# A change to a kernel

A Trainium2 kernel in Tile. Each change is traced through the code before it is run; then its result is given, and at the end why.

## The inputs

From the reference program:

~~~python
D_MODEL = 1024
BATCH = 1
SEQ = 1024
DEPTH = 2
GRID_W = 64
CTX_LEN = 256
N_MIXERS = 2
N_LRU_LAYERS = (DEPTH + 1) // 2
N_ATTN_LAYERS = DEPTH // 2
LRU_WIDTH = D_MODEL
LRU_BLOCKS = 8
LRU_BLOCK_W = LRU_WIDTH // LRU_BLOCKS
CONV_W = 4
LRU_C = 8.0
HEAD_DIM = 128
N_HEADS = D_MODEL // HEAD_DIM
N_KV_HEADS = 2
GROUP = N_HEADS // N_KV_HEADS
WINDOW = 128
QBLOCK = 128
QKV_WIDTH = (N_HEADS + 2 * N_KV_HEADS) * HEAD_DIM
ROPE_BASE = 10000.0
N_EXPERTS = 16
EXPERT_FF = 1024
CAPACITY_FACTOR = 2
NORM_EPS = 1e-6
NEG_INF = -1e30
kernel_name = "hybrid_rglru_swa_ecmoe_diffusion"
_drawn_inputs = setup_inputs
def setup_inputs(seed: int = 0) -> dict:
    key = jax.random.key(seed)
    ks = jax.random.split(key, 24)
    f32 = jnp.float32
    nrm = lambda k, shape, s: jax.random.normal(k, shape, f32) * s
    u = jax.random.uniform(ks[12], (N_LRU_LAYERS, 2, LRU_WIDTH), f32, minval=0.9, maxval=0.999)
    p = u ** (1.0 / LRU_C)
    lru_lambda = jnp.log(p) - jnp.log1p(-p)
    return {
        "x": nrm(ks[0], (BATCH, SEQ, D_MODEL), 1.0),
        "c": nrm(ks[1], (BATCH, D_MODEL), 1.0),
        "ctx": nrm(ks[2], (BATCH, CTX_LEN, D_MODEL), 1.0),
        "c_ctx": nrm(ks[3], (D_MODEL,), 1.0),
        "ada_w": nrm(ks[4], (DEPTH, D_MODEL, 6 * D_MODEL), 0.5 * D_MODEL ** -0.5),
        "ada_b": nrm(ks[5], (DEPTH, 6 * D_MODEL), 0.02),
        "norm1_g": 1.0 + nrm(ks[6], (DEPTH, D_MODEL), 0.02),
        "norm2_g": 1.0 + nrm(ks[7], (DEPTH, D_MODEL), 0.02),
        "lru_w_in": nrm(ks[8], (N_LRU_LAYERS, D_MODEL, 2 * LRU_WIDTH), D_MODEL ** -0.5),
        "lru_conv_w": nrm(ks[9], (N_LRU_LAYERS, CONV_W, LRU_WIDTH), CONV_W ** -0.5),
        "lru_conv_b": nrm(ks[10], (N_LRU_LAYERS, LRU_WIDTH), 0.02),
        "lru_gate_w": nrm(ks[11], (N_LRU_LAYERS, 2, LRU_BLOCKS, LRU_BLOCK_W, 2 * LRU_BLOCK_W), LRU_BLOCK_W ** -0.5),
        "lru_gate_b": nrm(ks[13], (N_LRU_LAYERS, 2, LRU_BLOCKS, 2 * LRU_BLOCK_W), 0.02),
        "lru_lambda": lru_lambda,
        "lru_w_out": nrm(ks[14], (N_LRU_LAYERS, LRU_WIDTH, D_MODEL), LRU_WIDTH ** -0.5),
        "attn_w_qkv": nrm(ks[15], (N_ATTN_LAYERS, D_MODEL, QKV_WIDTH), D_MODEL ** -0.5),
        "attn_sink": nrm(ks[16], (N_ATTN_LAYERS, N_HEADS), 0.5),
        "attn_w_o": nrm(ks[17], (N_ATTN_LAYERS, N_HEADS * HEAD_DIM, D_MODEL), (N_HEADS * HEAD_DIM) ** -0.5),
        "moe_router": nrm(ks[18], (DEPTH, D_MODEL, N_EXPERTS), D_MODEL ** -0.5),
        "moe_w_gate": nrm(ks[19], (DEPTH, N_EXPERTS, D_MODEL, EXPERT_FF), D_MODEL ** -0.5),
        "moe_w_up": nrm(ks[20], (DEPTH, N_EXPERTS, D_MODEL, EXPERT_FF), D_MODEL ** -0.5),
        "moe_w_down": nrm(ks[21], (DEPTH, N_EXPERTS, EXPERT_FF, D_MODEL), EXPERT_FF ** -0.5),
        "final_g": 1.0 + nrm(ks[22], (D_MODEL,), 0.02),
    }
def setup_inputs(seed=0):
    import zlib
    import numpy as np
    out = dict(_drawn_inputs(seed))
    spreads = {}
    factors = {'norm1_g': 4.123, 'norm2_g': 7.689, 'lru_gate_b': 8.0, 'attn_sink': 8.0, 'final_g': 2.856}
    for name, (base, spread) in spreads.items():
        noise = np.random.default_rng([zlib.crc32(name.encode()), seed]).standard_normal(out[name].shape)
        drawn = base * np.exp(spread * noise) if base else spread * noise
        out[name] = __import__('jax').numpy.asarray(drawn.astype(out[name].dtype))
    for name, factor in factors.items():
        out[name] = (out[name] * factor).astype(out[name].dtype)
    return out
~~~

## The kernel

This version passes the check below. Parts that the changes do not touch are left out, as marked.

~~~python
import math
from contextlib import ExitStack
import numpy as np
import concourse.bass as bass
import concourse.tile as tile
from concourse import mybir
from concourse._compat import with_exitstack
F32 = mybir.dt.float32
F32R = mybir.dt.float32r
BF16 = mybir.dt.bfloat16
I32 = mybir.dt.int32
AF = mybir.ActivationFunctionType
# ... lines 13 to 17 left out
D = 1024
# ... lines 19 to 29 left out
A_AT = (2, 3, 5)
X_AT = (3, 4, 5)
class Stream:
# ... lines 33 to 40 left out
    def add_pool(self, pool, bufs, upto=1 << 30, tag="raw"):
        self.pools.append([pool, bufs, [], upto, tag])
    def drop_pool(self, pool):
        self.pools = [p for p in self.pools if p[0] is not pool]
# ... lines 45 to 67 left out
    def done(self, i):
        for p in self.pools:
            if i in p[2]:
                p[2].remove(i)
        self.done_n.add(i)
        self.fill()
# ... lines 74 to 76 left out
    def tile(self, shape, dt, name=None, tag=None, bufs=4):
        n = self.n[tag] = self.n.get(tag, -1) + 1
        k = n % 4 == 3
        return self.pools[k].tile(shape, dt, name=name, tag=tag, bufs=1 if k else 3)
class Parts:
    def __init__(self, tc, es, name, groups, **kw):
        self.of = {}
# ... lines 84 to 88 left out
    def tile(self, shape, dt, name=None, tag=None, **kw):
        return self.of.get(tag, self.last).tile(shape, dt, name=name, tag=tag or name, **kw)
@with_exitstack
def hybrid_kernel(ctx: ExitStack, tc: tile.TileContext, I, out, dbg=None, stop=None):
    nc = tc.nc
    dbg = dbg or {}
    PE, ACT, DVE, POOL = nc.tensor, nc.scalar, nc.vector, nc.gpsimd
# ... lines 96 to 107 left out
    def const(name, shape, dt=F32, src=None, pool=cst, q=None):
        t = pool.tile(shape, dt, name=name, tag=name)
        (q or POOL).dma_start(t, src if src is not None else I[name])
        return t
    st = Stream(nc)
    raw0 = ctx.enter_context(tc.tile_pool(name="raw0", bufs=4))
    st.add_pool(raw0, 4)
    ids = {}
    def plan(key, aps):
        ids[key] = ids.get(key, []) + list(range(len(st.src), len(st.src) + len(aps)))
        st.src.extend(aps)
    def plan_ada(l, u, upto=4):
        plan(("ada", l, u), [I["ada_w"][l, u, c] for c in range(len(ids.get(("ada", l, u), [])), upto)])
# ... lines 121 to 151 left out
    def plan_moe(l):
        for m, e in moe_order():
            plan(("moe", l, e, m), [I["moe_w"][l, e, m, c] for c in range(4)])
# ... lines 155 to 188 left out
    st.limit = 1
# ... lines 190 to 192 left out
    st.limit = None
# ... lines 194 to 203 left out
    slots = {"l": late("slotl", [P, P, KT], BF16), "c": late("slotc", [P, P, 2], BF16)}
# ... lines 205 to 209 left out
    def ada_steps(l, u, psum, tag, bufs=2):
        ps = psum.tile([P, 512], F32, name=f"ada{l}_{u}", tag=tag, bufs=bufs)
        bias = ada_bias.pop((l, u), None)
        if bias is None:
            bias = cst.tile([P, 2, 256], F32, name="adab", tag="adab", bufs=1)
            ACT.dma_start(bias, I["ada_b"][l, u])
        for c, i in enumerate(ids[("ada", l, u)]):
# ... lines 217 to 223 left out
            st.done(i)
# ... lines 225 to 229 left out
        if (l, u) not in ((0, 0), (0, 1)):
            for row in range(2):
                POOL.dma_start(RT[l, u][row].rearrange("(j n) -> j n", j=4), r[row:P:32])
# ... lines 233 to 240 left out
    def load_row(pool, name, l, u, row, tag=None):
        t = pool.tile([P, D], F32, name=name, tag=tag or name)
        POOL.dma_start(t, RT[l, u][row].partition_broadcast(P))
        return t
    route_c = {}
    def route_load(l):
        rt = cst.tile([P, KT, 32], F32, name=f"router{l}", tag="router")
        POOL.dma_start(rt, I["router"][l])
        cols = cst.tile([P, 2, 2, KT], F32, name=f"rcol{l}", tag="rcol")
        for row in range(2 if l == 0 else 1):
            for k, u in ((0, 4), (1, 3)):
                POOL.dma_start(cols[:, row, k], RT[l, u][row].rearrange("(k p) -> p k", p=P))
# ... lines 253 to 275 left out
    def x_tile(i):
        return st.get(ids[("x", i // 2)][0])[:, (i % 2) * D:(i % 2 + 1) * D]
# ... lines 278 to 284 left out
    def x_turn(i):
# ... lines 286 to 292 left out
        if i % 2:
            st.done(ids[("x", i // 2)][0])
    CH = [(0, 256), (256, 768), (768, 1280)]
    W = {}
    def win_split(b, half):
        i = ids[("win", b)][0]
# ... lines 299 to 303 left out
        if half:
            st.done(i)
    def proj(ps, w, kts, chunks=(0, 1, 2)):
        h, l = w
        for kt in kts:
# ... lines 309 to 319 left out
    def mod_cols(half):
# ... lines 321 to 325 left out
        k0 = half * 4
        g = g1c[:, k0:k0 + 4].rearrange("p (j s) -> p s j", s=2)
        for row in (1, 0):
            DVE.scalar_tensor_tensor(Acol[:, row, k0:k0 + 4].rearrange("p (j s) -> p s j", s=2), v[:, :, 2:4, row],
                                     1.0, g, op0=OP.add, op1=OP.mult)
            DVE.tensor_copy(Bcol[:, row, k0:k0 + 4].rearrange("p (j s) -> p s j", s=2), v[:, :, 0:2, row])
    def mod(kts, n):
# ... lines 333 to 335 left out
        for k, kt in enumerate(kts + [None, None]):
            if kt is not None:
# ... lines 338 to 349 left out
        def tile(*_, **__):
            return psY[:, 2]
# ... lines 352 to 378 left out
    POOL.dma_start(b01, I["ada_b"][0, 1])
# ... lines 380 to 517 left out
    def chain_end(b):
# ... lines 519 to 522 left out
        if b < L:
            POOL.dma_start(ZT[0][b], y)
# ... lines 525 to 527 left out
    def z_load(n):
# ... lines 529 to 531 left out
        POOL.dma_start(z[:, 0:nz], ZT[0][0:nz, :, c:c + P].rearrange("b p t -> p b t"))
# ... lines 533 to 550 left out
    for b in range(L):
# ... lines 552 to 556 left out
        if b == L - 1:
            st.limit = ids[("wo", 0)][3]
# ... lines 559 to 591 left out
    def out_setup(l, tiles, zpool, get_w, last=None):
        o = Out()
        o.l, o.tiles, o.get_w, o.zpool, o.last = l, tiles, get_w, zpool, last
        o.nz = [NB if last is None else L if kd == "l" else L - 1 for kd, _, _ in tiles]
# ... lines 596 to 618 left out
        for kt in range(KT):
# ... lines 620 to 623 left out
    def out_load(o, n):
# ... lines 625 to 628 left out
        POOL.dma_start(z[:, 0:o.nz[n]], ZT[o.l][0:o.nz[n], :, c:c + P].rearrange("b p t -> p b t"))
        o.z[n] = z
    def out_xload(o, n):
# ... lines 632 to 635 left out
        POOL.dma_start(o.x[n], o.xsrc[kd](i))
# ... lines 637 to 646 left out
        o.seen.update((n, kt) for kt in kts)
# ... lines 648 to 651 left out
        for kt in kts:
# ... lines 653 to 655 left out
    def out_residual(o, n):
# ... lines 657 to 661 left out
        POOL.dma_start((XC if kd == "c" else XR[o.l])[i * P:(i + 1) * P], x)
        o.h2[n] = h
    def out_norm(o, n):
# ... lines 665 to 671 left out
        POOL.dma_start((HC if kd == "c" else HL[o.l])[i * P:(i + 1) * P], h)
# ... lines 673 to 731 left out
    def out_last(o, fill):
# ... lines 733 to 740 left out
        POOL.dma_start(XR[o.l][i * P:(i + 1) * P], x)
# ... lines 742 to 758 left out
        def finish(c):
            DVE.tensor_tensor(h[:, c], h[:, c], o.rows[kd, "B"][:, c], OP.add)
            if c.stop == D:
                POOL.dma_start(HL[o.l][i * P:(i + 1) * P], h)
        o.wait, o.fill = [lambda c=c: finish(c) for c in halves], fill
    def softmax(o, kd, t0, t1, aff=None):
        logits = o.logits[kd][:, t0:t1]
        n = t1 - t0
        if aff is None:
# ... lines 768 to 887 left out
    def moe_split(l):
# ... lines 889 to 891 left out
        def upto(k):
            while todo and todo[-1][0] <= k:
                kk, (m, e, c) = todo.pop()
                i = ids[("moe", l, e, m)][c]
# ... lines 896 to 901 left out
                if l == 1:
                    st.done(i)
        return {v: k for k, v in enumerate(order)}, sp, upto
    def moe(l, has_ctx, tail, rawx=None, ms=None):
        es2 = ExitStack()
        if l == 1:
            rawy1 = es2.enter_context(tc.tile_pool(name="rawy1", bufs=2))
            st.add_pool(rawy1, 2, ids[("moe", 1, NE - 1, 2)][-1] + 1)
            st.fill(lambda t: ACT.activation(t[:, 0:1], epst, AF.Copy))
        p = Parts(tc, es2, f"mp{l}", ("xgc yc sg a", "xgl ohc ah al yl", ""))
        ps = Parts(tc, es2, f"mps{l}", ("acc", "tp", "accc") if has_ctx else ("acc", "tp"), space=PSUM)
        early = rawx is not None
        if not early:
            rawx = es2.enter_context(tc.tile_pool(name="rawx0", bufs=RAWX[l]))
# ... lines 916 to 922 left out
                pool, tag = (cst, "adab") if kd == "l" else (p, "ohc")
                o = pool.tile([P, P, T[kd]], BF16, name="oh" + kd, tag=tag, bufs=1)
                DVE.tensor_tensor(o, slots[kd], tk[kd][0][:, e][:, None, :].to_broadcast([P, P, T[kd]]), OP.is_equal)
                oh[kd, e] = o
        def meta_b(e):
            for kd in kds:
                pt = ps.tile([P, 512], F32, name="mt", tag="tp", bufs=2)
                o = oh[kd, e]
                for i in range(T[kd]):
                    PE.matmul(pt[:, 0:5], o[:, :, i], tk[kd][1][:, i, e], start=(i == 0), stop=(i == T[kd] - 1))
                m = p.tile([P, 5], F32, name="m" + kd, tag="m" + kd, bufs=3)
                DVE.tensor_copy(m, pt[:, 0:5])
                ix = p.tile([P, 1], I32, name="ix" + kd, tag="ix" + kd, bufs=6)
                if kd == "c":
                    DVE.scalar_tensor_tensor(m[:, 0:1], m[:, 0:1], 128.0, m[:, 1:2], op0=OP.mult, op1=OP.add)
                    DVE.scalar_tensor_tensor(ix, m[:, 0:1], 4.0, quarter, op0=OP.mult, op1=OP.add)
                else:
                    DVE.scalar_tensor_tensor(ix, m[:, 0:1], 128.0, m[:, 1:2], op0=OP.mult, op1=OP.add)
                w = D if kd == "l" else 256
                t = p.tile([P, w], F32, name="xg" + kd, tag="xg" + kd, bufs=3 - l)
                POOL.indirect_dma_start(out=t, out_offset=None, in_=rowsrc[kd],
                                        in_offset=bass.IndirectOffsetOnAxis(ap=ix[:, :1], axis=0))
                xg[kd, e] = t
                g = p.tile([P, 1], F32, name="g" + kd, tag="g" + kd, bufs=6)
                DVE.tensor_tensor(g, m[:, 2:3], m[:, 3:4], OP.add)
                DVE.tensor_tensor(g, g, m[:, 4:5], OP.add)
                if kd == "c":
                    ix, g = p.tile([64, 1], I32, name="iy", tag="iyc", bufs=6), g[0:64]
                    DVE.scalar_tensor_tensor(ix, m[0:64, 0:1], 2.0, quarter[0:64], op0=OP.mult, op1=OP.add)
                meta[kd, e] = (ix, g)
        def to_stationary(src, nm, bufs):
            h = p.tile([P, KT, P], F32R, name=nm + "h", tag=nm + "h", bufs=bufs)
            lo = p.tile([P, KT, P], F32R, name=nm + "l", tag=nm + "l", bufs=bufs)
            def half(hh):
                tp = transpose4(ps, src, hh * 512, "tp")
                split(h[:, 4 * hh:4 * hh + 4], lo[:, 4 * hh:4 * hh + 4], v4(tp))
            return (h, lo), [lambda: half(0), lambda: half(1)]
        def to_stationary_c(src, nm, n):
            m, w = KT // n, 32 * n
            tp = ps.tile([P, 512], F32, name="tpc", tag="tp", bufs=2)
            for q in range(m):
                PE.transpose(tp[:, q * w:(q + 1) * w], src[:, q * P:(q + 1) * P], ident[0:w, 0:w])
            o = p.tile([P, m, w], F32, name=nm + "c", tag=nm + "c", bufs=2)
            ACT.activation(o, tp[:, 0:256].rearrange("p (a b) -> p a b", a=m), AF.Copy)
            return [o[:, kt % m, 32 * (kt // m):32 * (kt // m) + 32] for kt in range(KT)]
        def joined(t, accc):
            ACT.activation(t, accc[64:128], AF.Copy)
            DVE.tensor_tensor(t, t, accc[0:64], OP.add)
        def prep_x(e):
            X["l", e], steps = to_stationary(xg.pop(("l", e)), "x", 2)
            if has_ctx:
                def c_():
                    X["c", e] = to_stationary_c(xg.pop(("c", e)), "x", 4)
                steps.append(c_)
            return steps
        def prep_a(e, nm="a"):
            Act["l", e], steps = to_stationary(Act["l", e], nm, 1 if nm == "a" else 2)
            if has_ctx:
                def c_():
                    Act["c", e] = to_stationary_c(Act["c", e], "a", 2)
                steps.append(c_)
            return steps
        pos_in, sp, split_upto = ms or moe_split(l)
        AHEAD = 3 if l == 0 else 2
        def matrix(m, e, side, side_c, hooks, after_ctx=None):
            acc = ps.tile([P, D], F32, name="acc", tag="acc", bufs=2)
            accc = ps.tile([P, 512], F32, name="accc", tag="accc", bufs=2) if has_ctx else None
            k0 = pos_in[m, e, 0]
            def ctx_mm(c):
                i = ids[("moe", l, e, m)][c]
                w = st.get(i)
                for j in range(4):
                    r, n = j // 2, j % 2
                    PE.matmul(accc[32 * j:32 * j + 32], side_c[2 * c + r], w[:, r * D + n * 512:r * D + (n + 1) * 512],
                              start=c == 0, stop=c == 3)
                if not (after_ctx and c == 3):
                    st.done(i)
            dead = []
            if after_ctx:
                split_upto(k0 + AHEAD - 1)
# ... lines 1003 to 1014 stand in the diff
                    ctx_mm(kt // 2)
                if kt % 2:
                    dead.append(k)
                if kt == KT - 1:
                    for k2 in dead:
                        sp.pop(k2)
                for f in hooks.get(kt, ()):
                    f()
            return acc, accc
        def gate_mm(e, hooks):
            a, ac = matrix(0, e, X["l", e], X.get(("c", e)), hooks)
            sg = p.tile([P, D], F32, name="sg", tag="sg", bufs=1)
            ACT.activation(sg, a, AF.Silu)
            SG["l", e] = sg
            if has_ctx:
                sc_ = p.tile([64, 512], F32, name="sgc", tag="sgc", bufs=1)
                joined(sc_, ac)
                ACT.activation(sc_, sc_, AF.Silu)
                SG["c", e] = sc_
        def up_mm(e, hooks):
            u, uc = matrix(1, e, X.pop(("l", e)), X.pop(("c", e), None), hooks)
            a = p.tile([P, D], F32, name="a", tag="a", bufs=1)
            DVE.tensor_tensor(a, SG.pop(("l", e)), u, OP.mult)
            Act["l", e] = a
            if has_ctx:
                a = p.tile([64, 512], F32, name="acx", tag="acx", bufs=1)
                joined(a, uc)
                DVE.tensor_tensor(a, SG.pop(("c", e)), a, OP.mult)
                Act["c", e] = a
        def put(kd, e, src):
            row = g2row if kd == "l" else g2c
            t = p.tile([P, D] if kd == "l" else [64, 512], F32, name="y" + kd, tag="y" + kd,
                       bufs=2 if kd == "l" and l == 0 else 1)
            ix, g = meta.pop((kd, e))
            if kd == "c":
                joined(t, src)
                src = t
            DVE.scalar_tensor_tensor(t, src, g, row, op0=OP.mult, op1=OP.mult)
            POOL.indirect_dma_start(out=rowdst[kd], out_offset=bass.IndirectOffsetOnAxis(ap=ix[:, :1], axis=0), in_=t,
                                    in_offset=None, compute_op=OP.add)
        def down_mm(e, hooks, after_ctx=None, use=None):
            y, yc = matrix(2, e, Act.pop(("l", e)), Act.pop(("c", e), None), hooks, after_ctx)
            if use:
                return use(y)
            if has_ctx and not after_ctx:
                put("c", e, yc)
            put("l", e, y)
        run = lambda fs: [f() for f in fs]
        def place_at(at, fs):
            r = {}
            for k, f in zip(at, fs):
                r.setdefault(k, []).append(f)
            return r
        meta_a(0)
        meta_b(0)
        meta_a(1)
        split_upto(2 if early else 0)
        run(prep_x(0))
        if not early:
            st.add_pool(rawx, RAWX[l], ids[("moe", l, NE - 1, 2)][-1] + 1)
            st.fill(first_word)
        split_upto(1)
        meta_b(1)
        meta_a(2)
        g2row = load_row(p, "g2row", l, 5, 0)
        g2row1[0] = g2row
        if has_ctx:
            g2c = p.tile([64, 512], F32, name="g2c")
            for j in range(2):
                POOL.dma_start(g2c[32 * j:32 * j + 32], RT[l, 5][1, j * 512:(j + 1) * 512].partition_broadcast(32))
        gate_mm(0, {6: [lambda: meta_b(2)]})
        up_mm(0, place_at(X_AT, prep_x(1)))
        for e in range(NE - 1):
            if e == 4 and l == 0:
                arow["A"] = load_row(xap, "arA", 1, 1, 0)
                arow["B"] = load_row(xap, "arB", 1, 0, 0)
            hooks = place_at(A_AT, prep_a(e))
            if e + 3 < NE:
                hooks.setdefault(1, []).append(lambda: meta_a(e + 3))
                hooks.setdefault(6, []).append(lambda: meta_b(e + 3))
            if e + 2 == NE:
                t_end = tail(p, ps, down_mm, joined if has_ctx else None, meta, oh, (g2row, g2c) if has_ctx else None)
            gate_mm(e + 1, hooks)
# ... lines 1098 to 1107 left out
    def wo_split0(c):
        i = ids[("wo", 0)][c]
        split(woH[:, 2 * c:2 * c + 2], woL[:, 2 * c:2 * c + 2], st.get(i).rearrange("p (a b) -> p a b", a=2))
        st.done(i)
    st.limit = None
# ... lines 1113 to 1128 left out
    def split2(n):
# ... lines 1130 to 1132 left out
        return lambda: POOL.tensor_tensor(z2[1], z[:, 0:L], z2[0].bitcast(F32), OP.subtract)
# ... lines 1134 to 1140 left out
    for c in cols:
        f, y = last["t", 0], last["y"]
        for d in range(2):
# ... lines 1144 to 1146 left out
            seed = 0.0 if c is cols[0] else i[:, 0:1] if d else i[:, CTX - 1:CTX]
# ... lines 1148 to 1151 left out
        if c is cols[0]:
# ... lines 1153 to 1156 left out
    st.done("y")
    if "zt" in dbg:
        POOL.dma_start(ZT[0][L], z7[:, 0:NTOK])
        POOL.dma_start(dbg["zt"], ZT[0])
# ... lines 1161 to 1165 left out
    i_x = ids[("xc",)][0]
# ... lines 1167 to 1175 left out
    out_prod(o0, 0, [L])
    out_prod(o0, 1, [L])
    out_prod(o0, 2, range(L))
    for n in range(2):
        out_residual(o0, n)
    for n in range(2):
        out_norm(o0, n)
    out_rows(o0, "l")
    between = {1: [(0, 0)], 2: [(0, 1)], 3: [(1, 0)], 4: [(1, 1), (0, 2)], 6: [(1, 2)]}
    for kt in range(L):
        out_prod(o0, 3, [kt])
        for n, stage in between.get(kt, ()):
            out_route(o0, n, stage)
        if kt == 4:
            out_zsplit(o0, 4)
    out_prod(o0, 2, [L])
    ctx_choice = topk_steps(o0, "c", 2, 32)
    def side0(n, kt):
        if n == 3 and kt == 0:
            st.done(i_x)
        if n == 3 and kt == 3:
            out_router(o0, "l")
        if n >= 4 and kt in (3, 5):
            next(ctx_choice, None)
    out_run(o0, 3, side0)
    for _ in ctx_choice:
        pass
    out_last(o0, ada_steps(*LAST_FILL, o0.ps, "acc1", 1))
    topk_run(o0)
    o0.es.close()
    es_x.close()
    for nm, src in (("x1l", XR[0]), ("x1c", XC), ("h2l", HL[0]), ("h2c", HC)):
        if nm in dbg:
            POOL.dma_start(dbg[nm], src)
    if "posl" in dbg:
        for nm in ("l", "c"):
            t = moep.tile([P, KT if nm == "l" else 2, 16], F32, name="dbgp" + nm)
            DVE.tensor_copy(t, tk[nm][0].rearrange("p e t -> p t e"))
            POOL.dma_start(dbg["pos" + nm], t)
    if stop in (1, 2):
        return
    wspA = ctx.enter_context(tc.tile_pool(name="wspA", bufs=1))
    wspB = ctx.enter_context(tc.tile_pool(name="wspB", bufs=1))
    wspl = Ring(wspA, wspB)
    wq = {}
    def wq_split(c, pool, nb, halves=(0, 1)):
        for hf in halves:
            i = ids[("qkv",)][2 * c + hf]
            h = pool.tile([P, 4, 512], F32R, name=f"wqh{c}{hf}", tag="wh", bufs=nb)
            lo = pool.tile([P, 4, 512], F32R, name=f"wql{c}{hf}", tag="wl", bufs=nb)
            split(h, lo, st.get(i).rearrange("p (a b) -> p a b", a=4))
            st.done(i)
            wq[c, hf] = (h, lo)
    def ln(p, x, junk, rowA, rowB):
        ss = p.tile([P, 1], F32, name="ss", tag="ss", bufs=3)
        ACT.activation(junk, x, AF.Square, accum_out=ss)
        r = rstd_of(p, ss)
        DVE.scalar_tensor_tensor(x, x, r, rowA, op0=OP.mult, op1=OP.mult)
        DVE.tensor_tensor(x, x, rowB, OP.add)
    def qkv_prod(u, hl, c):
        for kt in range(KT):
            wh, wl = wq[c, kt // 4]
            mm3(u, hl[0][:, kt], hl[1][:, kt], wh[:, kt % 4], wl[:, kt % 4], 512, kt == 0, kt == KT - 1)
    def k_turn(ps, k):
        tp = ps.tile([P, 512], F32, name="tpk", tag="tp", bufs=2)
        for g in range(2):
            PE.transpose(tp[:, g * P:(g + 1) * P], k[:, g * P:(g + 1) * P], ident)
        return tp
    def k_store(p, ps, k, t):
        tp = k_turn(ps, k)
        kT = p.tile([P, 2, P], F32, name="kT", tag="xc", bufs=2)
        ACT.activation(kT, tp[:, 0:256].rearrange("p (a b) -> p a b", a=2), AF.Copy)
        POOL.dma_start(KD[t], kT)
    hx, hs, us, kq, arow = {}, {}, {}, {}, {}
    def a_load(n):
        hx[n] = xap.tile([P, D], F32, name="xa", tag="xa", bufs=2)
        POOL.dma_start(hx[n], XR[0][n * P:(n + 1) * P])
    def tail0(p, ps, down_mm, joined, meta, oh, rows):
        X, row, back_c = {}, {}, {}
        for k, u in (("A", 1), ("B", 0)):
# ... lines 1256 to 1261 stand in the diff
            tp = ps.tile([P, 512], F32, name="to", tag="tp", bufs=2)
            for i in range(2):
# ... lines 1264 to 1271 stand in the diff
            g = meta.pop(("c", NE - 1))[1]
            for j in range(2):
                q = slice(32 * j, 32 * j + 32)
                DVE.scalar_tensor_tensor(back_c["y"][q, j * 512:(j + 1) * 512], t[q], g[q], rows[1][q], op0=OP.mult,
                                         op1=OP.mult)
            ACT.activation(warm, epst, AF.Sqrt)
        def add(i):
            for a in (0, 512):
                d = ps.tile([P, 512], F32, name="accc", tag="accc", bufs=2)
                PE.matmul(d, back_c["oh"][:, i], back_c["y"][:, a:a + 512], start=True, stop=True)
                DVE.tensor_tensor(X[i][:, a:a + 512], X[i][:, a:a + 512], d, OP.add)
        def norm(i):
            junk = p.tile([P, D], F32, name="junk", tag="a")
            ln(p, X[i], junk, row["A"], row["B"])
        def more(n):
            st.limit = ids[("qkv",)][n]
            st.fill(first_word)
        hl = []
        def turn(i):
            h = p.tile([P, KT, P], F32R, name="xh", tag="xh", bufs=2)
            lo = p.tile([P, KT, P], F32R, name="xl", tag="xl", bufs=2)
            for hh in range(2):
                tp = transpose4(ps, X[i], hh * 512, "tp")
# ... lines 1295 to 1306 stand in the diff
            wq_split(1, wspl, 4)
            st.limit = ids[("wo", 1)][0]
            st.fill(first_word)
            for n in range(2):
                ln(p, hx[n], p.tile([P, D], F32, name="junk", tag="a"), arow["A"], arow["B"])
            us = []
            for i in range(2):
                u = ps.tile([P, 512], F32, name="ukv", tag="acc", bufs=2)
                qkv_prod(u, hl[i], 0)
                us.append(u)
                k = p.tile([P, 256], F32, name="kc", tag="xgc", bufs=3)
                ACT.activation(k, u[:, 0:256], AF.Copy)
                v = p.tile([P, 256], F32, name="vc", tag="ac", bufs=2)
                ACT.activation(v, u[:, 256:512], AF.Copy)
                POOL.dma_start(VD[i], v)
                us[i] = k
            for i in range(2):
                k_store(p, ps, us[i], i)
        return t_end
    es_a = ExitStack()
    xap = es_a.enter_context(tc.tile_pool(name="xap", bufs=1))
    st.limit = ids[("qkv",)][1]
    moe(0, True, tail0)
    for nm, src in (("x2l", XR[0]), ("x2c", XC)):
        if nm in dbg:
            POOL.dma_start(dbg[nm], src)
    if stop == 3:
        es_a.close()
        return
    es5 = ExitStack()
    pk = es_a.enter_context(tc.tile_pool(name="pk", bufs=1))
    kH = pk.tile([P, 2, NTOK], F32R, name="kH")
    kL = pk.tile([P, 2, NTOK], F32R, name="kL")
    p = Parts(tc, es5, "pa", ("hah hal cs", "wh", "junk qt qro kro rt vst kr"))
    ps = Parts(tc, es5, "pas", ("u0 u1", "u2", "tp"), space=PSUM)
    def a_norm(n):
        junk = p.tile([P, D], BF16, name="junk", tag="junk")
        ln(p, hx[n], junk, arow["A"], arow["B"])
    def a_turn(n):
        h = p.tile([P, KT, P], F32R, name="hah", tag="hah", bufs=2)
        lo = p.tile([P, KT, P], F32R, name="hal", tag="hal", bufs=2)
        x = hx.pop(n)
        for hh in range(2):
            tp = transpose4(ps, x, hh * 512, "tp")
            split(h[:, 4 * hh:4 * hh + 4], lo[:, 4 * hh:4 * hh + 4], v4(tp))
        hs[n] = (h, lo)
    def a_prod(n, c):
        u = ps.tile([P, 512], F32, name=f"u{c}", tag=f"u{c}", bufs=2)
        qkv_prod(u, hs[n], c)
        us[n, c] = u
    def rope(dst, src, nh, cs):
        v = lambda a: a.rearrange("p (h d) -> p h d", d=HD)
        t = p.tile([P, 512], F32, name="rt", tag="rt", bufs=1)[:, 0:nh * HD]
        sw = src.rearrange("p (g s f) -> p g s f", s=2, f=32)[:, :, ::-1]
        sn = cs[:, 1].rearrange("p (r s f) -> p r s f", r=2, s=2)
        DVE.tensor_tensor(v(dst), v(src), cs[:, 0][:, None, :].to_broadcast([P, nh, HD]), OP.mult)
        for h in range(nh):
            DVE.tensor_tensor(t[:, h * HD:(h + 1) * HD].rearrange("p (r s f) -> p r s f", r=2, s=2),
                              sw[:, 2 * h:2 * h + 2], sn, OP.mult)
        DVE.tensor_tensor(dst, dst, t, OP.add)
    def a_kv(n):
        u0 = us.pop((n, 0))
        v = p.tile([P, 256], F32, name="vst", tag="vst", bufs=1)
        ACT.activation(v, u0[:, 256:512], AF.Copy)
        POOL.dma_start(VD[2 + n], v)
        k = p.tile([P, 256], F32, name="kro", tag="kro", bufs=1)
        cs = css.pop(n)
        rope(k, u0[:, 0:256], 2, cs)
        q = p.tile([P, D], F32, name="qro", tag="qro", bufs=1)
        kq[n] = (k, q, cs)
    def a_q(n, c):
        k, q, cs = kq[n]
        rope(q[:, (c - 1) * 512:c * 512], us.pop((n, c)), 4, cs)
    def k_split(t, src):
        a = t * P
        split(kH[:, :, a:a + P], kL[:, :, a:a + P], src.rearrange("p (g t) -> p g t", g=2))
    def a_store(n):
        k, q, _ = kq.pop(n)
        k_split(2 + n, k_turn(ps, k)[:, 0:256])
        qt = p.tile([P, NH, P], F32, name="qt", tag="qt", bufs=1)
# ... lines 1387 to 1389 left out
        POOL.dma_start(QT[n], qt)
    def kc_load():
        r = p.tile([P, 2, 256], F32, name="kr", tag="kr")
        POOL.dma_start(r, KD.rearrange("t p g k -> p t (g k)"))
        return r
    def wq2_split():
        for hf in range(2):
            i = ids[("qkv",)][4 + hf]
# ... lines 1398 to 1402 left out
        st.limit = None
        for hf in range(2):
            st.done(ids[("qkv",)][4 + hf])
    qs, qr, vr = {}, {}, {}
    def q_load(n):
        qr[n] = xap.tile([P, NH, P], F32, name="qr", tag="xa", bufs=2)
        POOL.dma_start(qr[n], QT[n])
# ... lines 1410 to 1415 left out
    def v_load(t0, n):
        r = wspl.tile([P, 8, 256], F32, name="vr", tag="wl", bufs=4)
        POOL.dma_start(r[:, 0:n], VD[t0:t0 + n].rearrange("t p d -> p t d"))
# ... lines 1419 to 1421 left out
    def cs_load(n):
        css[n] = p.tile([P, 2, HD], F32, name="cs", tag="cs", bufs=2)
        POOL.dma_start(css[n], I["rope"][n])
# ... lines 1425 to 1455 left out
    for hf in range(2):
        st.done(f"wql2{hf}")
    a_store(KT - 1)
    if "qt" in dbg:
        POOL.dma_start(dbg["qt"], QT)
# ... lines 1461 to 1552 left out
    def out_o(n, g):
        ot = v4(otw[:, g * 512:(g + 1) * 512])
        ACT.activation(ot, v4(po.pop((n, g))), AF.Copy)
        POOL.dma_start(ZT[1][4 * g:4 * g + 4, :, n * P:(n + 1) * P].rearrange("b p t -> p b t"), ot)
    wo1 = {}
    def wo_split1(c, k):
        i = ids[("wo", 1)][c]
# ... lines 1560 to 1562 left out
        if k:
            st.done(i)
# ... lines 1565 to 1618 left out
    if "zt1" in dbg:
        POOL.dma_start(dbg["zt1"], ZT[1])
# ... lines 1621 to 1627 left out
    i_z = ids[("z1",)][0]
# ... lines 1629 to 1633 left out
    st.limit = ids[("moe", 1, 0, 0)][0]
# ... lines 1635 to 1638 left out
    def side1(n, kt):
        if n == 0 and kt == 3:
            out_router(o1, "l")
            st.done(i_z)
# ... lines 1643 to 1645 left out
        if n == 1 and kt == 1:
            st.add_pool(rawx1, RAWX[1], ids[("moe", 1, NE - 1, 2)][-1] + 1)
        if 1 <= n <= 5 and kt in (1, 5):
            st.limit += 1
            st.fill(first_word)
            if n == 5:
                st.limit = ids[("fin",)][0]
        if n == KT - 1 and kt in (1, 3):
            ms1[2](kt // 2)
        if n == KT - 1 and kt == 7:
            for t in ("wh", "wl"):
                st.add_pool(wspB, 1, ids[("moe", 1, NE - 1, 2)][-1] + 1, t)
# ... lines 1658 to 1664 left out
    def tail1_end(p, ps, down_mm, meta, oh):
        e = NE - 1
        st.limit = None
# ... lines 1668 to 1671 left out
        ohT = p.tile([P, KT, P], F32R, name="ohT", tag="ah")
# ... lines 1673 to 1688 left out
        def norm_a(i):
            x = st.get(ids[("fin",)][i // 2])[:, (i % 2) * D:(i % 2 + 1) * D]
# ... lines 1691 to 1720 left out
    moe(1, False, tail1, rawx1, ms1)
# ... lines 1722 to 1775 left out
    same = (q[:, None] % 16) == (q[None, :] % 16)
# ... lines 1777 to 1811 left out
~~~

## The check

Each version is built for the chip and then run in the instruction-level simulator with its race detector on. The run must end, and the outputs must be finite and agree with the reference within bounds. A version can fail by a data race, a semaphore race, a deadlock, NaN or inf, wrong values, a read of memory that it has not written, or a refusal by the build. The simulator fills memory that was never written with NaN and refuses most reads of bytes that still belong to an earlier tile. Tile gives a tile its slot at its first write; tiles of one tag take their slots in the order in which the code first writes them, while other ready work may be reordered; a deadlock over slots is found when the kernel is built. The race detector takes semaphore waits and drains, with what follows from them, as order. Queue order serves between TensorE's matmuls and transposes, except in the row-tile case below; on another engine it does not order a compute instruction's write after an earlier compute instruction's read, whatever the distance. It also counts as data races, when nothing orders them, two engines on one PSUM bank and 32-partition quadrant, reads included; two matmuls from different row tiles of one tiling mode into one bank and quadrant; and two Pool instructions in which different Q7 cores both read or both write the same 16 partitions, the cores being counted from each operand's start partition. A wait on an engine's compute instruction covers its earlier compute instructions. Most reads of SBUF or PSUM bytes last written under another tensor's name are refused, padding included.

## Change 1, to the kernel above

~~~diff
--- before.py
+++ after.py
@@ -1003,12 +1003,12 @@
                 for c in range(4):
                     ctx_mm(c)
                 after_ctx(accc)
-                split_upto(k0 + AHEAD)
-                st.done(ids[("moe", l, e, m)][3])
             for kt in range(KT):
                 k = k0 + kt // 2
                 if kt % 2 == 0:
-                    split_upto(k + AHEAD)
+                    split_upto(k + AHEAD - (after_ctx is not None))
+                    if after_ctx and kt == 2:
+                        st.done(ids[("moe", l, e, m)][3])
                 h, lo = sp[k]
                 mm3(acc, side[0][:, kt], side[1][:, kt], h[:, kt % 2], lo[:, kt % 2], D, kt == 0, kt == KT - 1)
                 if has_ctx and not after_ctx and kt % 2:
@@ -1256,6 +1256,8 @@
             row[k] = p.tile([P, D], F32, name="cr" + k, tag="xgl", bufs=3)
             POOL.dma_start(row[k], RT[1, u][1].partition_broadcast(P))
         def back():
+            back_c["y"] = p.tile([64, D], F32, name="y2", tag="ah")
+            POOL.memset(back_c["y"], 0.0)
             for i, tag in enumerate(("sg", "xgl")):
                 X[i] = p.tile([P, D], F32, name="xc1", tag=tag, bufs=3 if i else 1)
                 POOL.dma_start(X[i], XC[i * P:(i + 1) * P])
@@ -1264,8 +1266,6 @@
                 PE.matmul(tp[0:64, i * P:(i + 1) * P], oh["c", NE - 1][:, 0:64, i], identb, start=True, stop=True)
             back_c["oh"] = p.tile([64, 2, P], F32, name="ohT", tag="ac", bufs=2)
             ACT.activation(back_c["oh"], tp[0:64, 0:256].rearrange("p (a b) -> p a b", a=2), AF.Copy)
-            back_c["y"] = p.tile([64, D], F32, name="y2", tag="ah")
-            POOL.memset(back_c["y"], 0.0)
         def t_ctx(yc):
             t = p.tile([64, 512], F32, name="yc", tag="acx")
             joined(t, yc)
@@ -1295,12 +1295,11 @@
                 split(h[:, 4 * hh:4 * hh + 4], lo[:, 4 * hh:4 * hh + 4], v4(tp))
             hl.append((h, lo))
         wq_ = lambda hf: wq_split(0, wspl, 4, (hf,))
-        hooks = {0: [lambda: more(4)], 1: [lambda: add(0), lambda: wq_(0)],
-                 3: [lambda: add(1), lambda: norm(0), lambda: wq_(1)], 7: [lambda: turn(0)]}
+        hooks = {1: [lambda: add(0)], 2: [lambda: more(4), lambda: add(1)], 3: [lambda: norm(0), lambda: wq_(0)],
+                 5: [lambda: turn(0)], 6: [lambda: norm(1)], 7: [lambda: wq_(1)]}
         def t_end():
             back()
             down_mm(NE - 1, hooks, t_ctx)
-            norm(1)
             turn(1)
             for n in range(2):
                 a_load(n)
~~~

### Trace

1. The hunks.
 - `matrix`: with `after_ctx`, the split of down chunk 3 and its `st.done` move from before the loop to kt = 2. This touches the `sp` tiles and the raw slots.
 - `back` (two hunks): the `y2` tile (`[64, D]` F32, tag `ah`) and its Pool `memset` move ahead of the `X[i]` loads.
 - `hooks`: `more(4)` goes from kt 0 to 2, `add(1)` from 3 to 2, `wq_(0)` from 1 to 3, `wq_(1)` from 3 to 7, `turn(0)` from 7 to 5, and `norm(1)` from after `down_mm` to 6. Tags: `accc`, `tp`, `xh`, `xl`, `a`, `ss`, `rstd`, `wh`, `wl`, raw.

2. Is every split written before its matmul? In layer 0 `AHEAD = 3`, and `split_upto(k0 + AHEAD - 1)` gives chunks k0..k0+2 before the context matmuls. At kt = 0, `split_upto(k + 3 - 1)` asks for k0+2, which adds nothing. At kt = 2, k = k0+1 and the request is k0+3, so chunk 3 is split. At kt = 4 and 6 the requests are k0+4 and k0+5, past the last matrix. `h, lo = sp[k]` first wants k0+3 at kt = 6, four trips after the split. For calls with `after_ctx` None, `(after_ctx is not None)` is 0, so those loops are as before.

3. Can chunk 3's raw bytes be replaced too soon? `ctx_mm(3)` skips its `done`: `if not (after_ctx and c == 3)`. The only other reader is the split at kt = 2, and `st.done(ids[("moe", l, e, m)][3])` follows it in the same trip. No reader is traced after the release, and it is called once, since kt == 2 occurs once. The raw slot is merely held longer.

4. Does the stream starve? `wq_(0)` at kt = 3 reads qkv[0] and `wq_(1)` at kt = 7 reads qkv[1]. Hooks run after the trip's matmuls, so at kt = 2 the order is split, `done`, then `more(4)`, which raises the limit and fills. By then all four down chunks are done, as they were when `more(4)` stood at kt = 0. Both reads follow the raised limit. The body of `fill` is left out; nothing printed makes the later fill offer fewer slots.

5. Could the split ring lock up? Lines 896 to 901 are left out, so whether `sp` shares the `wspl` tags is not shown. Taking the tighter case, sharing, with 192 layer-0 chunks numbered from 0: down chunks are 188 to 191, and `k = n % 4 == 3` sends 191 to the second pool. Tile 191 needs 187, which belongs to an earlier matrix. It is called at kt = 2, before 192 at kt = 3, so the numbering stands. Tile 192 needs 188, last read at kt = 1; 193 at kt = 7 needs 189, last read at kt = 3. Each slot's last reader is earlier in the PE order than the waiting split. In `wq_split(1, ...)`, 194 and 195 come after the loop. No cycle appears.

6. `y2` earlier: who holds `ah`? That tag has one buffer for the stationary activations. The call for expert 15 is left out. If it used `ah`, the `add(0)` matmul at kt = 1 would wait for `y2`, which would wait for matmuls up to kt = 7; the starting version has that same dependence and builds, so expert 15 must sit elsewhere, and `nm` with two buffers allows `xh`. Then `y2` waits for down of expert 14, already traced if `back()` runs after it; the `t_end` call is left out. The memset covers all 64 by 1024 elements, under the final name, before `t_ctx` writes its quadrants. Its Pool partitions start at 0, so it keeps each core on its own 16 partitions. The X loads behind it only start later; nothing the memset waits for reads X.

7. `turn(0)` at kt = 5 needs an `xh` and an `xl` slot while expert 15's down still runs. With two buffers, one may hold expert 15's activations; the other held X of 15, whose last reader is `up_mm(15)` through `X.pop`. `turn(0)` takes that one. `turn(1)` needs the second and remains after `down_mm`. This closes.

8. Values: `add(0)` at 1, `norm(0)` at 3, `turn(0)` at 5; `add(1)` at 2, `norm(1)` at 6, `turn(1)` after. All adds follow `after_ctx(accc)`, which fills `y2`. The four `d` tiles rotate through two `accc` slots, each released by a DVE add with no later PE need. Groups there stay in their own banks, so `acc` keeps its open accumulation; the Trainium skill's PSUM page makes clearing a matter of bank and quadrant. Junk tag `a` follows expert 15's transposed `a`, and the second norm waits for the first's junk.

9. Forecast: no fault found. The riskiest access is `turn(0)`'s `xh` write inside the down loop, closed by `X.pop(("l", e))` in `up_mm`. Next is chunk 3's late split, closed by kt = 6 being its first read. What remains is in left-out lines.

Verdict before the run: it passes the check (chance of passing: 85 in 100).

### Result

The version passed the check.

## Why change 1 passed

A near version deadlocked:

~~~text
DeadlockException: Deadlock detected!
Tile raw257_10429 (needed by I-10430, InstMemset from kernel.py::886) is waiting for a slot of tag 'raw' of pool 'raw0' (bufs=4); all of that tag's slots are held by raw253_10339, raw254_10368, raw255_10423, raw256_10426.
Tile accc_10454 (needed by I-10455, InstMatmult from kernel.py::1280) is waiting for a slot of tag 'accc' (without tag= or offset=, a tile's tag is its name) of pool 'mps02' (bufs=2); all of that tag's slots are held by accc_10438, accc_10441.
If the tiles on a line above must be live at the same time, raise bufs= for their tag or give some of them another tag.
  line 1806, in kernel: with tile.TileContext(nc) as tc:
~~~

From that version to this one:

~~~diff
--- before.py
+++ after.py
@@ -1004,9 +1004,10 @@
                     ctx_mm(c)
                 after_ctx(accc)
-                st.done(ids[("moe", l, e, m)][3])
             for kt in range(KT):
                 k = k0 + kt // 2
                 if kt % 2 == 0:
                     split_upto(k + AHEAD - (after_ctx is not None))
+                    if after_ctx and kt == 2:
+                        st.done(ids[("moe", l, e, m)][3])
                 h, lo = sp[k]
                 mm3(acc, side[0][:, kt], side[1][:, kt], h[:, kt % 2], lo[:, kt % 2], D, kt == 0, kt == KT - 1)
@@ -1295,5 +1296,5 @@
             hl.append((h, lo))
         wq_ = lambda hf: wq_split(0, wspl, 4, (hf,))
-        hooks = {0: [lambda: more(4)], 1: [lambda: add(0)], 2: [lambda: add(1)], 3: [lambda: norm(0), lambda: wq_(0)],
+        hooks = {1: [lambda: add(0)], 2: [lambda: more(4), lambda: add(1)], 3: [lambda: norm(0), lambda: wq_(0)],
                  5: [lambda: turn(0)], 6: [lambda: norm(1)], 7: [lambda: wq_(1)]}
         def t_end():
~~~

The likeliest break was the raw slot of the last down matrix's chunk 3. Its split, traced at kt = 2, is its last reader, while `done` calls `self.fill()` and `more(4)` fills further.

The near version ran `st.done(ids[("moe", l, e, m)][3])` before the loop and `more(4)` at kt = 0. The stream then counted the slot free before the split existed. The message shows `raw257_10429`, needed by a memset, waiting for one of four slots. The ids fit raw253 as chunk 3, raw254 as qkv[0], and raw255 to raw257 as `more(4)`'s three tiles (likely; the message does not name chunks). raw253 could be freed only by a split traced later. The `accc` line is likely the same blockage: `add(0)` holds both buffers, and `add(1)` waits behind stalled work.

Here `split_upto(...)`, then `done`, then `more(4)` in the hooks run in that order at kt = 2. The starting kernel had `split_upto(k0 + AHEAD)` before its `done`. The rule rests on the task's check and the message: a tag's tiles take slots in code order, and where the refill's first write would stand ahead of the old tile's last reader in an engine's fixed order and no other slot of the tag can come free, a release may be announced only after the last reader is written. Whether moving `done` alone suffices was not run.

On a chip. No chip run of this version is shown, and a pass in the simulator leaves that open.

The trace in hindsight. Steps 3 and 4 decided it: "No reader is traced after the release", and the order split, `done`, `more(4)` at kt = 2. Step 3 asks about bytes "replaced too soon", whereas the near run shows the same order fault as a slot deadlock; its sentence on readers after the release covers both. The recount holds: requests k0+2 to k0+5, chunks 188 to 191 of 192, and ring tiles 192 and 193 needing 188 and 189.

Steps 2 and 5 rest on left-out `moe_order` and splitting lines, step 4 on the left-out body of `fill`. Step 6 guessed, from the starting version building, that expert 15 avoids `ah`; step 7 builds on that. The pass settles these doubts for the build and simulator only. Step 9 ranked `turn(0)` above the chunk 3 release.

To carry over. When a change postpones the last read of a streamed buffer, check that the bookkeeping call that frees its slot, and any call that raises the fill limit into that slot, still come after that read in code order.
